# A change to a kernel

A Trainium2 kernel in raw Bass. Each change is traced through the code before it is run; then its result is given, and at the end why.

## The inputs

From the reference program:

~~~python
D_MODEL = 1024
BATCH = 1
SEQ = 512
DEPTH = 2
N_MIXERS = 2
HEAD_DIM = 64
V_DIM = 2 * HEAD_DIM
N_HEADS = D_MODEL // V_DIM
QK_WIDTH = N_HEADS * 2 * HEAD_DIM
V_WIDTH = N_HEADS * V_DIM
ROT_DIM = HEAD_DIM // 4
ROPE_THETA = 500000.0
Q_BLOCK = 128
CONV_WIDTH = 3
CONV_DIM = D_MODEL
D_FF = 4 * D_MODEL
EPS = 1e-6
N_ATTN = (DEPTH + 1) // 2
N_CONV = DEPTH // 2
N_A_LAYERS = DEPTH // 2
N_B_LAYERS = DEPTH - N_A_LAYERS
DN_ALPHA = (2 * DEPTH) ** 0.25
DN_BETA = (8 * DEPTH) ** -0.25
SSD_EXPAND = 2
SSD_D_INNER = SSD_EXPAND * D_MODEL
SSD_HEAD_DIM = 64
SSD_N_HEADS = SSD_D_INNER // SSD_HEAD_DIM
SSD_N_GROUPS = 8
SSD_HEADS_PER_GROUP = SSD_N_HEADS // SSD_N_GROUPS
SSD_D_STATE = 128
SSD_CONV = 4
SSD_CHUNK = 128
SSD_GN = SSD_N_GROUPS * SSD_D_STATE
SSD_CONV_DIM = SSD_D_INNER + 2 * SSD_GN
SSD_IN_DIM = 2 * SSD_D_INNER + 2 * SSD_GN + SSD_N_HEADS
SSD_DT_MIN = 0.001
SSD_DT_MAX = 0.1
MLA_N_HEADS = D_MODEL // 128
MLA_Q_RANK = 384
MLA_KV_RANK = 256
MLA_NOPE = 128
def setup_inputs(seed=0):
    out = dict(first_inputs(seed))
    for name, value in second_inputs(seed + 1).items():
        if name != "x":
            out[name + "_2"] = value
    return out
def setup_inputs(seed=0):
    import zlib
    import numpy as np
    out = dict(_drawn_inputs(seed))
    spreads = {}
    factors = {'attn_lambda_q2': 8.0,
     'norm_mlp_post': 3.092,
     'ssd_conv_b_2': 8.0,
     'ssd_D_2': 8.0,
     'ssd_norm_g_2': 8.0,
     'kv_norm_g_2': 8.0,
     'kv_up_k_2': 3.083,
     'q_down_proj_2': 2.676,
     'q_norm_g_2': 8.0,
     'q_up_proj_2': 2.731,
     'ffn_conv_b_2': 6.678}
    for name, (base, spread) in spreads.items():
        noise = np.random.default_rng([zlib.crc32(name.encode()), seed]).standard_normal(out[name].shape)
        drawn = base * np.exp(spread * noise) if base else spread * noise
        out[name] = __import__('jax').numpy.asarray(drawn.astype(out[name].dtype))
    for name, factor in factors.items():
        out[name] = (out[name] * factor).astype(out[name].dtype)
    return out
~~~

## The kernel

This version passes the check below. Parts that the changes do not touch are left out, as marked.

~~~python
import math
from contextlib import ExitStack, contextmanager
import numpy as np
import concourse.bass as bass
from concourse import mybir
F32 = mybir.dt.float32
F32R = mybir.dt.float32r
I32 = mybir.dt.int32
ACT = mybir.ActivationFunctionType
ALU = mybir.AluOpType
AX_X = mybir.AxisListType.X
P = 128
T = 512
TB = T // P
D = 1024
DT_ = D // P
HEADS = 8
NEG = -float(2 ** 100)
SEED = 8
# ... lines 20 to 23 left out
HALF_ROT = 8
# ... lines 25 to 30 left out
GROUPS = 8
# ... lines 32 to 36 left out
FFN_T = FFN // P
FFN_HALVES = (10, 12)
MLA_NOPE, MLA_ROPE = 128, 64
# ... lines 40 to 47 left out
    at, n = {}, 0
# ... lines 49 to 52 left out
        at[name] = n
# ... lines 54 to 56 left out
    at, n = {}, 0
    for name, k in (("ident", P), ("ones", P), ("rot2", P), ("causal", P), ("mask", P),
                    ("cos", T), ("sin", T)):
        at[name] = n
# ... lines 61 to 65 left out
        self.first = None
# ... lines 67 to 73 left out
        self.slot, self.k, self.width, self.source, self.use, self.freed = slot, k, width, source, use, freed
# ... lines 75 to 77 left out
def program(nc, a, out, sections=SECTIONS):
    ctx = ExitStack()
    V, NV = vector_columns()
    C, NC = constant_columns()
    def sb(name, shape, dt=F32):
        return ctx.enter_context(nc.sbuf_tensor(name, shape, dt))
    xT = sb("xT", [P, DT_, T])
    acc = sb("acc", [P, DT_, T])
# ... lines 86 to 89 left out
    hh = sb("hh", [P, DT_, T], F32R)
    hl = sb("hl", [P, DT_, T], F32R)
# ... lines 92 to 105 left out
    ln = sb("ln", [P, 16])
    ps = ctx.enter_context(nc.psum_tensor("ps", [P, 8, T], F32))
    ident, ones = con[:, C["ident"]:C["ident"] + P], con[:, C["ones"]:C["ones"] + P]
    rot2 = con[:, C["rot2"]:C["rot2"] + P]
    ident_r, mask_r = cr[:, 0:P], cr[:, P:2 * P]
    causal = con[:, C["causal"]:C["causal"] + P].rearrange("p (a t) -> p a t", a=1).to_broadcast([P, 2, P])
    running = nc.dram_tensor("running", (SSD_H, RUN_W), F32, kind="Internal").ap()
    stat4, rstd4, half4 = sm[:, 0:4], sm[:, 4:8], sm[:, 8:12]
    lam = sm[:, 12:13]
    mx, nm, den, inv = sm[:, 16:24], sm[:, 24:32], sm[:, 32:40], sm[:, 40:48]
    oss, ovar, orstd = sm[:, 48:52], sm[:, 52:56], sm[:, 56:60]
    subg = sm[:, 60:61]
# ... lines 118 to 124 stand in the diff
        landed = [new(f"landed{k}") for k in range(RING)]
        hi_done = new("hi_done")
        lo_done = new("lo_done")
        multiplied = new("multiplied")
        gathered = new("gathered")
        sq_sum = new("sq_sum")
        shifted = new("shifted")
        ln_small = new("ln_small")
# ... lines 133 to 137 left out
        cross_stat = new("cross_stat")
        cross_var = new("cross_var")
        cross_rstd = new("cross_rstd")
        cross_bc = new("cross_bc")
# ... lines 142 to 154 left out
        normed = new("normed")
        x_new = new("x_new")
        h_hi = new("h_hi")
        h_lo = new("h_lo")
# ... lines 159 to 239 left out
        z_silu = new("z_silu")
# ... lines 241 to 270 left out
    def v(name, j=0):
        if isinstance(j, int):
            return vec[:, V[name] + j:V[name] + j + 1]
        return vec[:, bass.ds(j + V[name], 1)]
# ... lines 275 to 296 left out
    for section in sections:
# ... lines 298 to 307 left out
        elif section.startswith("mlp"):
            layer = int(section[-1])
# ... lines 310 to 313 left out
        elif section.startswith("ffn"):
            layer = int(section[-1])
# ... lines 316 to 367 left out
        st.first = len(slabs)
# ... lines 369 to 379 left out
    def load_slabs(sp, first, end, behind=None):
        for n, slab in enumerate(slabs[first:end], first):
# ... lines 382 to 385 left out
            to = stg[:, slab.slot, 0:slab.k * slab.width].rearrange("p (k c) -> p k c", k=slab.k)
# ... lines 387 to 391 left out
    class Split:
        def __init__(self):
            self.hi_next = self.lo_next = 0
        def hi(self, act, end):
            while self.hi_next < min(end, len(slabs)):
# ... lines 397 to 399 left out
                act.activation(wh[:, slab.slot, w], stg[:, slab.slot, w], ACT.Copy).then_inc(s.hi_done, 1)
                self.hi_next += 1
        def lo(self, pool, end):
            while self.lo_next < min(end, len(slabs)):
                slab = slabs[self.lo_next]
                pool.wait_ge(s.hi_done, self.lo_next + 1)
                w = slice(0, slab.k * slab.width)
                pool.tensor_tensor(wl[:, slab.slot, w], stg[:, slab.slot, w], wh[:, slab.slot, w].bitcast(F32),
                                   ALU.subtract).then_inc(s.lo_done, 1)
                self.lo_next += 1
    split = Split()
# ... lines 411 to 437 left out
    def multiply_together(pe, st, parts, i, h):
        for pos, _ in parts:
            pe.wait_ge(s.lo_done, st.at(pos, i) + 1)
        for j in range(DT_):
            h.ready(pe, j)
            for pos, po in parts:
                slot, width = slabs[st.at(pos, i)].slot, slabs[st.at(pos, i)].width
                w = slice(j * width, j * width + po.shape[0])
                end = product(pe, po, wh[:, slot, w], wl[:, slot, w], hh[:, j, :], hl[:, j, :], j == 0, j == DT_ - 1)
# ... lines 447 to 452 left out
    def tally(name, n):
        tallies[name] = tallies.get(name, 0) + n
        return tallies[name] - n
    class Dense:
        def __init__(self, st, xh, xl, parts, ready, kind, gather=None, from_parts=False, tail=0):
            self.gather, self.from_parts, self.tail = gather, from_parts, tail
            self.shift = gather == "sums"
            self.st, self.xh, self.xl, self.parts, self.ready, self.kind = st, xh, xl, parts, ready, kind
            self.tiles = len(st.slabs) // parts
            self.ring = 4 if tail else min(self.tiles, 4)
            self.bank = 4 if parts > 1 or (self.tiles > 4 and not tail) else 0
            self.full = DT_ - tail
            self.before = acc_before[0]
# ... lines 466 to 472 stand in the diff
        def order(self):
            return [(n, n // self.tiles, n % self.tiles) for n in range(self.full)]
        early, rows, ahead = 0, {}, False
        def part(self, pe, n, end):
            self.rows = dict(self.rows)
# ... lines 478 to 481 left out
            for j in range(j0, end):
                w = slice(j * P, (j + 1) * P)
# ... lines 484 to 486 left out
        def begin(self, count, banks, ahead=False):
# ... lines 488 to 509 left out
        def tensor(self, pe):
            st = self.st
            for n, i, t in self.order()[self.early:]:
                if n not in self.rows:
                    pe.wait_ge(s.acc_done, SEED + self.before + self.bank_user(n))
# ... lines 515 to 532 left out
        def scalar(self, act):
# ... lines 534 to 536 left out
            for n, i, t in self.order():
                hi_after(act, st, (t + 1) * self.parts - 1, i)
                if self.gather == "squares":
                    act.wait_ge(s.acc_done, n + (SEED + self.before + 1))
                    act.wait_ge(s.sq_sum, n + (SEED + self.g0))
# ... lines 542 to 635 left out
        def shifted_gpsimd(self, pool):
            def low(n):
                lo_after(pool, self.st, (n % self.tiles + 1) * self.parts - 1, n // self.tiles)
# ... lines 639 to 657 left out
        def evict(self, dve, n, po, cols=slice(0, T)):
# ... lines 659 to 666 left out
        def vector(self, dve):
# ... lines 668 to 672 left out
            for j, i, t in self.order():
# ... lines 674 to 683 left out
                if self.gather:
                    dve.wait_ge(s.acc_sq, j + (self.sq0 + 1))
                    src = tmp[:, 4 + j % 2, :]
# ... lines 687 to 692 left out
        def done(self, eng, j):
            eng.wait_ge(s.acc_done, SEED + self.before + j + 1)
    tiles_before = [0]
    hidden_before = [0]
    class Up:
# ... lines 698 to 713 left out
        ahead, more = 4, 2
        first = 4
# ... lines 716 to 749 left out
    def half_columns(half):
        return slice(half * T // 2, (half + 1) * T // 2)
    class Reduction:
# ... lines 753 to 755 left out
        def __init__(self, n, width, eps, bank, bank_in=7, squares=None):
# ... lines 757 to 768 left out
        def stat(self, pe, j):
            pe.wait_ge(s.stat_in, self.q0 + j + 1)
            src = tmp[:, 4 + j % 2, :]
# ... lines 772 to 824 left out
    class Plain:
        gain = None
# ... lines 827 to 894 left out
    class Crossing:
        STAT, SPREAD = (5, 9)
# ... lines 897 to 913 left out
        def number(self, half, n):
            return half * len(self.tail) + n - self.tail[0]
        def tail_products(self, pe, half):
            d = self.dense
            st, cols = d.st, half_columns(half)
# ... lines 919 to 938 left out
        def bank_free(self, pe, half, n):
            d = self.dense
            users = [m + 1 for m in range(d.full) if d.bank_of(m) == self.bank[half, n]]
            pe.wait_ge(s.acc_done, SEED + d.before + max(users, default=1))
            if d.shift and d.parts == 1 and not d.ahead:
                for k in range(d.full - 2, d.full):
                    if self.bank[half, n] == 5 + k % 2:
                        pe.wait_ge(s.sq_sum, SEED + d.g0 + k + 2)
        def head_products(self, pe, half):
            parts = self.next.head(pe)
            cols = half_columns(half)
# ... lines 950 to 952 left out
            first = self.next.first if half == 1 else len(parts)
            for some in (parts[:first], parts[first:]):
                for j in range(DT_ if some else 0):
                    pe.wait_ge(s.h_lo, self.then.h + half * DT_ + j + 1)
                    for k, po in some:
                        slab = slabs[k]
                        w = slice(j * slab.width, j * slab.width + po.shape[0])
                        end = product(pe, po[:, cols], wh[:, slab.slot, w], wl[:, slab.slot, w], hh[:, j, cols],
                                      hl[:, j, cols], j == 0, j == DT_ - 1)
                        if half == 1 and j == DT_ - 1:
                            end.then_inc(s.multiplied, 1)
                    if some[0] is parts[0]:
                        yield j
                    elif j == 2:
                        self.next.turn_in(pe)
        def tensor(self, pe):
            for _ in self.tail_products(pe, 0):
                pass
# ... lines 971 to 987 stand in the diff
            bank, cols, k = self.bank[half, n], half_columns(half), self.number(half, n)
            act.wait_ge(s.tail_acc, self.e0 + k + 1)
            act.activation(ps[:, bank, cols], acc[:, n, cols], ACT.Square).then_inc(s.acc_sq, 1)
        def scalar(self, act):
            split.hi(act, self.split_at + self.ahead())
# ... lines 993 to 996 left out
            for j in range(DT_):
                self.high(act, 0, j)
                if j == (1 if self.next else 0):
                    self.tail_square(act, 1, DT_ - 1)
            if self.next:
                split.hi(act, self.split_at + self.ahead() + 1)
            for j in range(DT_):
                self.high(act, 1, j)
            if self.next:
                split.hi(act, self.split_at + self.ahead() + self.next.more)
        def ahead(self):
            return self.next.ahead if self.next else 0
        def tail_out(self, dve, half, n):
            d, k = self.dense, self.number(half, n)
            if half == 0:
                dve.wait_ge(s.tail_mm, self.m0 + k + 1)
            else:
                wait_product(dve, d.st, (n % d.tiles + 1) * d.parts - 1, n // d.tiles)
            cols = half_columns(half)
            d.evict(dve, n, ps[:, self.bank[half, n], cols], cols).then_inc(s.tail_acc, 1)
        def tail_sum(self, dve, half, n):
            k, cols = self.number(half, n), half_columns(half)
            dve.wait_ge(s.acc_sq, self.q0 + k + 1)
            dve.wait_ge(s.sq_sum, self.a0 + k)
            room = self.squares[:, cols]
            dve.tensor_tensor(room, room, ps[:, self.bank[half, n], cols], ALU.add).then_inc(s.sq_sum, 1)
        def vector(self, dve):
            for n in self.tail:
# ... lines 1025 to 1039 stand in the diff
                            self.tail_sum(dve, 1, n)
                        self.tail_out(dve, 1, DT_ - 1)
                    if half == 0 and j == total:
# ... lines 1043 to 1051 stand in the diff
            pool.wait_ge(s.cross_var, self.v1 + half + 1)
            pool.tensor_tensor(rstd4[:, b], stat4[:, b], half4[:, b], ALU.pow).then_inc(s.cross_rstd, 1)
        def low(self, eng, half, j):
            cols = half_columns(half)
            eng.wait_ge(s.h_hi, self.then.h + half * DT_ + j + 1)
# ... lines 1057 to 1064 stand in the diff
            pool.wait_ge(s.h_lo, self.then.h + 1)
            for j in range(1, DT_):
                self.low(pool, 0, j)
                if j == 3:
                    self.power(pool, 1)
            split.lo(pool, self.split_at + self.ahead() + 1)
            for j in range(DT_):
                self.low(pool, 1, j)
            split.lo(pool, self.split_at + self.ahead() + self.next.more)
        def done(self, eng, j, half=1):
            eng.wait_ge(s.x_new, self.x + half * DT_ + j + 1)
    class SquareCrossing(Crossing):
        squares = gather
        def __init__(self, gain, layer, dense, then, factor=None):
            super().__init__(gain, layer, dense, then())
            self.factor = factor
            self.s1, self.v1, self.b1 = tally("cross_stat", 2), tally("cross_var", 2), tally("cross_bc", 2)
            self.n = tally("norm", 2 * DT_)
        def stat(self, pe, half):
            bank = self.bank[half, DT_ - 1]
            pe.wait_ge(s.sq_sum, self.a0 + self.number(half, DT_ - 1) + 1)
# ... lines 1086 to 1088 left out
            end.then_inc(s.cross_stat, 1)
        def spread(self, pe, half):
            bank = self.bank[half, DT_ - 1]
            pe.wait_ge(s.cross_rstd, self.r0 + half + 1)
            for b in (2 * half, 2 * half + 1):
                end = pe.transpose(ps[:, bank, b * P:(b + 1) * P], rstd4[:, b:b + 1].to_broadcast([P, P]), ident)
            end.then_inc(s.cross_bc, 1)
        def source(self, j):
            return acc[:, j, :] if self.then.gain else xT[:, j, :]
        def high(self, act, half, j):
            cols = half_columns(half)
# ... lines 1100 to 1109 stand in the diff
            sums = ps[:, self.bank[half, DT_ - 1], half * T // 2 + 2 * half:half * T // 2 + 2 * half + 2]
            if self.factor:
                self.factor.wait_factor(dve)
                dve.scalar_tensor_tensor(stat4[:, b], sums, 1.0 / D, r_four[:, b], ALU.mult,
                                         ALU.add).then_inc(s.cross_var, 1)
            else:
                dve.tensor_scalar(stat4[:, b], sums, 1.0 / D, EPS, ALU.mult, ALU.add).then_inc(s.cross_var, 1)
        def first(self, dve, half, j):
            cols = half_columns(half)
            if j == 0:
                dve.wait_ge(s.cross_bc, self.b1 + half + 1)
            room = ps[:, self.scratch, 256 * (j % 2):256 * (j % 2) + 256]
            dve.scalar_tensor_tensor(room, acc[:, j, cols], v(self.gain, self.layer * DT_ + j),
                                     ps[:, self.bank[half, DT_ - 1], cols], ALU.mult, ALU.mult).then_inc(s.normed, 1)
        def second(self, dve, half, j):
            cols, k = half_columns(half), half * DT_ + j
            room = ps[:, self.scratch, 256 * (j % 2):256 * (j % 2) + 256]
            dve.wait_ge(s.normed, self.n + k + 1)
            dve.tensor_tensor(xT[:, j, cols], xT[:, j, cols], room, ALU.add).then_inc(s.x_new, 1)
    class LayerCrossing(Crossing):
        squares = gather2
        def __init__(self, gain, bias, layer, dense, last=False):
# ... lines 1132 to 1138 stand in the diff
            tally("gathered", dense.summed())
            self.h = 0 if last else self.then.h
        def bank_free(self, pe, half, n):
            super().bank_free(pe, half, n)
            if self.dense.parts == 1 and (half, n) == (1, DT_ - 1):
                pe.wait_ge(s.shifted, self.dense.sh0 + DT_)
        def stat(self, pe, half):
            n0 = half * T // 2
            parts = [(gather, 0)] + [(acc[:, n, :], 0) for n in range(self.dense.summed(), DT_)] + [(gather2, 2)]
            pe.wait_ge(s.gathered, self.f1)
            for k, (src, to) in enumerate(parts):
                if k == 1:
                    pe.wait_ge(s.tail_acc, self.e0 + self.number(half, DT_ - 1) + 1)
                if src is gather2:
                    pe.wait_ge(s.sq_sum, self.a0 + self.number(half, DT_ - 1) + 1)
                for b in range(2):
                    c = n0 + b * P
# ... lines 1156 to 1170 stand in the diff
        def source(self, j):
# ... lines 1172 to 1182 stand in the diff
        def variance(self, dve, half):
            dve.wait_ge(s.cross_stat, self.s1 + half + 1)
# ... lines 1185 to 1211 stand in the diff
    SCORE = {(c, 3): (c, 0) for c in range(2)} | {(c, 2): (2 + c, 0) for c in range(2)}
    SCORE |= {(c, 0): (2 + c, 384) for c in range(2)} | {(c, 1): (4, 256 * c) for c in range(2)}
    def score_place(h, c, b):
        return (6, 0) if (c, b) == (1, 1) and 0 < h < HEADS - 1 else SCORE[c, b]
    POFF = {0: 0, 1: 128, 2: 384, 3: 768}
    def attended(eng_transpose, src, done):
        for kt in (0, 1, 3, 2):
            bank, off = TRI[kt]
            for b in range(kt, TB):
                end = eng_transpose(ps[:, bank, off + (b - kt) * P:off + (b - kt + 1) * P],
                                    src[:, POFF[b] + kt * P:POFF[b] + (kt + 1) * P], ident)
            if kt != 1:
                end.then_inc(done, 1)
    class DiffAttention:
        V_, Q_, K_, A_ = 8, 9, 10, 11
# ... lines 1227 to 1233 left out
        def rows(self, pe, h, c, j0, j1):
            number = self.st.at(c, h)
            slot = slabs[number].slot
            pe.wait_ge(s.lo_done, number + 1)
# ... lines 1238 to 1285 left out
        def rotate(self, sp, h, c):
# ... lines 1287 to 1291 left out
            for base in (0, 64):
                for half in range(2):
                    to, src = (slice(base + x * HALF_ROT, base + (x + 1) * HALF_ROT) for x in (half, 1 - half))
# ... lines 1295 to 1306 left out
        def tensor(self, pe):
            def norm(j):
# ... lines 1309 to 1355 left out
        def exps(self, act, h):
            for n, b in enumerate(ORDER):
                act.wait_ge(s.negmax, 4 * h + MAXED[b])
                for c in range(2):
                    bank, off = score_place(h, c, b)
                    w = (b + 1) * P
                    act.activation(self.prob[c][:, POFF[b]:POFF[b] + w], ps[:, bank, off:off + w], ACT.Exp,
                                   bias=nm[:, 2 * n + c:2 * n + c + 1], scale=64 ** -0.5,
# ... lines 1364 to 1422 left out
        def softmax(self, dve, h):
# ... lines 1424 to 1432 left out
            for n, b in enumerate(ORDER):
                r = slice(POFF[b], POFF[b] + (b + 1) * P)
                i0, i1 = inv[:, 2 * n:2 * n + 1], inv[:, 2 * n + 1:2 * n + 2]
# ... lines 1436 to 1518 left out
    class ShortConv:
# ... lines 1520 to 1537 left out
        ahead, more = 4, 2
        first = 3
        def head(self, pe):
            return [(self.st.at(n, 0), ps[:, n, :]) for n in range(3)]
        def scalar(self, act):
            for j in range(DT_):
                act.wait_ge(s.stat_used, SEED + self.h.red.s0 + j - 1)
                act.activation(ps[:, 6 + j % 2, :], xT[:, j, :], ACT.Square).then_inc(s.stat_in, 1)
            for i in loop(act, 4):
                for u in range(2):
                    if i == 0 and u == 0:
                        split.hi(act, self.st.at(2, 1))
                        self.h.red.ready(act)
                        act.activation(self.r, ps[:, 7, :], ACT.Copy).then_inc(s.conv_factor, 1)
                        act.activation(self.r_squared, ps[:, 7, :], ACT.Square).then_inc(s.conv_factor, 1)
                    act.wait_ge(s.conv_u, 2 * i + (SEED + u + 1))
                    act.activation(tmp[:, 3 * u + 2, :], tmp[:, 3 * u + 1, :], ACT.Copy,
                                   scale=v("conv_w", 16 + 2 * i + u)).then_inc(s.conv_scaled, 1)
                    hi_after(act, self.st, 3 * u + 1, i)
                    act.wait_ge(s.gated, 2 * i + (SEED + u + 1))
                    act.activation(tile(bh, 2 * i + u), tmp[:, 3 * u, :], ACT.Copy).then_inc(s.hid_hi, 1)
# ... lines 1559 to 1579 left out
        def vector(self, dve):
# ... lines 1581 to 1583 left out
            for i in loop(dve, 4):
                for u in range(2):
# ... lines 1586 to 1604 left out
                    dve.tensor_tensor(tile(bl, 2 * i + u), t0, tile(bh, 2 * i + u).bitcast(F32),
                                      ALU.subtract).then_inc(s.hid_lo, 1)
# ... lines 1607 to 1609 left out
    class GatedUp:
        def __init__(self, st, layer, tile0, h):
            self.fresh = tile0 == 0
            self.st, self.w0, self.b0, self.h = st, layer * 3 * 2 * FFN_T + tile0, layer * 2 * FFN_T + tile0, h
            self.before = tally("ffn_bank", 4 * st.iters)
            self.n = tally("ffn_tiles", 2 * st.iters)
# ... lines 1616 to 1622 stand in the diff
        def taps(self, n, tap, i, u):
            return v("ffn_w", 2 * i + (self.w0 + tap * 2 * FFN_T + n * FFN_T + u))
        def tensor(self, pe):
            for i in loop(pe, self.st.iters, int(self.fresh)):
                for t in range(4):
                    pe.wait_ge(s.conv_read, 4 * i + (SEED + self.before + t - 3))
                    multiply(pe, self.st, t, i, ps[:, t, :], hh, hl, 0)
        def scalar(self, act):
            for i in loop(act, self.st.iters):
                for u in range(2):
                    act.wait_ge(s.hid_lo, 2 * i + (self.hid + u - 1))
                    for n in range(2):
                        wait_product(act, self.st, 2 * u + n, i)
                        act.activation(tmp[:, 3 * u + n, :], ps[:, 2 * u + n, :], ACT.Identity,
                                       bias=v("ffn_b", 2 * i + (self.b0 + n * FFN_T + u)),
                                       scale=self.taps(n, 2, i, u)).then_inc(s.ffn_scaled, 1)
                        hi_after(act, self.st, 2 * u + n, i)
                    act.wait_ge(s.conv_read, 4 * i + (SEED + self.before + 2 * u + 1))
                    act.activation(tmp[:, 3 * u + 2, :], tmp[:, 3 * u, :], ACT.Tanh, scale=0.5).then_inc(s.ffn_gate, 1)
                    act.wait_ge(s.ffn_hidden, 2 * i + (self.n + u + 1))
                    act.activation(tile(bh, 2 * i + u), tmp[:, 3 * u + 1, :], ACT.Copy).then_inc(s.hid_hi, 1)
        def vector(self, dve):
            for i in loop(dve, self.st.iters):
                for u in range(2):
# ... lines 1647 to 1660 left out
                    dve.tensor_tensor(tile(bl, 2 * i + u), value, tile(bh, 2 * i + u).bitcast(F32),
                                      ALU.subtract).then_inc(s.hid_lo, 1)
        def gpsimd(self, pool):
            lo_stage(pool, self.st)
    class Latents:
# ... lines 1666 to 1668 left out
        scale = (MLA_NOPE + MLA_ROPE) ** -0.5
# ... lines 1670 to 1676 left out
        def tensor(self, pe):
# ... lines 1678 to 1685 left out
            number = self.st.at(5, 0)
            slab = slabs[number]
            pe.wait_ge(s.lo_done, number + 1)
# ... lines 1689 to 1709 left out
        ahead, more = 4, 2
        first = 4
# ... lines 1712 to 1819 left out
    class LatentAttention:
        QN, QR, KN, A_ = 8, 9, 10, 12
        V_ = (11, 15)
# ... lines 1823 to 1826 left out
        scale = (MLA_NOPE + MLA_ROPE) ** -0.5
# ... lines 1828 to 1838 left out
        def number(self, kind, n):
            st, pos, i = self.weights(kind, n)
            return st.at(pos, i)
# ... lines 1842 to 1849 left out
        def project_value(self, pe, p):
            if p:
                pe.wait_ge(s.m_rope, 3 * p + 1)
            number = self.number("value", p)
# ... lines 1854 to 1936 left out
        def exps(self, act, h):
            for n, b in enumerate((3, 2, 0, 1)):
# ... lines 1939 to 1941 left out
                act.activation(self.prob[:, POFF[b]:POFF[b] + w], ps[:, bank, off:off + w], ACT.Exp,
                               bias=nm[:, n:n + 1], scale=Latents.q_scale[:, b:b + 1],
# ... lines 1944 to 1962 left out
        def value_views(self):
            for n, bank in enumerate(self.V_BANK):
                for e in range(2):
                    src = ps[:, bank, :].rearrange("p (b e c) -> p b e c", b=2, e=2)[:, :, e, :]
                    to = [x[:, self.V_[e], n * 256:(n + 1) * 256].rearrange("p (b c) -> p b c", b=2) for x in (bh, bl)]
# ... lines 1968 to 2016 left out
        def low(self, dve, h, n, t, src):
            dve.wait_ge(s.m_hi, 2 * h + n + 1)
            dve.tensor_tensor(bl[:, t, :], src, bh[:, t, :].bitcast(F32), ALU.subtract).then_inc(s.m_lo, 1)
# ... lines 2020 to 2072 left out
    class StepSizes:
# ... lines 2074 to 2077 left out
        ahead, more = 4, 1
        first = 2
# ... lines 2080 to 2082 left out
        def turn_in(self, pe):
            pe.wait_ge(s.dt_done, 1)
            for r in range(TB):
                end = pe.transpose(ps[:, 5, r * SSD_H:(r + 1) * SSD_H], acc[0:SSD_H, 0, r * P:(r + 1) * P],
                                   ident[0:SSD_H, 0:SSD_H])
            end.then_inc(s.cum_t, 1)
# ... lines 2089 to 2153 left out
    class Ssd:
# ... lines 2155 to 2166 left out
        def project(self, pe, i, pos, ready=None):
# ... lines 2168 to 2172 left out
            elif pos in (1, 2):
                pe.wait_ge(s.z_silu, 2 * j + (SEED + pos - 2))
# ... lines 2175 to 2188 left out
        def spread_sums(self, sp, j, pair):
            for k in (2 * pair, 2 * pair + 1):
# ... lines 2191 to 2195 left out
                sp.dma_start(self.decay[k].rearrange("p a t -> p (a t)")[:, 0:RUN_W],
                             running[h:h + 1, :].to_broadcast([P, RUN_W])).then_inc(s.decay_in[pair], 16)
# ... lines 2198 to 2219 left out
        def turn_x(self, pe, i):
            j = i + self.g0
            for c in range(TB):
                for p in range(2):
# ... lines 2224 to 2226 left out
                    end = pe.transpose(ps[:, 3 + c // 2, o:o + P], x[:, c * P:(c + 1) * P], ident)
                if c % 2:
                    end.then_inc(s.x_nat, 1)
        def tensor(self, pe):
            out = self.out.together(pe)
            def fill(steps):
                for _ in range(steps):
                    next(out, None)
            def body(i, group, ahead, norm=False):
# ... lines 2236 to 2239 left out
                if ahead and i + self.g0:
                    self.project(pe, i + 1, 0)
                if norm:
                    self.group_spread(pe, i - 1)
                for k in range(HPG):
# ... lines 2245 to 2252 stand in the diff
                    self.turn_x(pe, i + 1)
                    self.project(pe, i + 1, 5)
                if group and ahead:
                    self.group_sums(pe, i)
            if self.i0 == 0:
                self.project(pe, 0, 3)
                self.project(pe, 0, 4, lambda j: self.steps.turn_back(pe) if j == 1 else None)
                self.project(pe, 0, 5)
                self.steps.turn(pe)
# ... lines 2262 to 2273 stand in the diff
                fill(2)
                self.group_spread(pe, 3)
            else:
                self.out.part(pe, 3, 6)
                self.group_sums(pe, 3)
# ... lines 2279 to 2282 left out
        def scaled(self, act, i, n):
            j = i + self.g0
            wait_product(act, self.st, n, i - self.i0)
            if j and n == 0:
                act.wait_ge(s.bc_lo, 2 * j - 1)
            elif j and n == 2:
                act.wait_ge(s.sc_silu, 4 * j - 1)
            elif j:
                act.wait_ge(s.z_silu, 2 * j + (SEED + n // 2 - 1))
            act.activation(tmp[:, 1 + n, :], ps[:, self.bank_of(i, n), :], ACT.Identity, bias=self.conv_col(i, n, 4),
                           scale=self.conv_col(i, n, 3)).then_inc(s.sc_scaled, 1)
# ... lines 2294 to 2301 left out
        def bc_high(self, act, i, n):
# ... lines 2303 to 2305 left out
            act.activation(bh[:, self.B_ + n, :], tmp[:, 1 + n, :], ACT.Copy).then_inc(s.bc_hi, 1)
        def z_gates(self, act, i, n):
            wait_product(act, self.st, 4 + n, i - self.i0)
# ... lines 2309 to 2314 left out
        def x_copy(self, act, i):
            for c in range(2):
                act.wait_ge(s.x_nat, 2 * (i + self.g0) + c + 1)
                act.activation(self.x_turned[:, c, :], ps[:, 3 + c, :], ACT.Copy).then_inc(s.x_copied, 1)
        def head_exps(self, act, j, k):
# ... lines 2320 to 2322 left out
            for r in range(TB):
# ... lines 2324 to 2326 left out
                act.activation(e, e, ACT.Exp, bias=neg_cum[:, c:c + 1]).then_inc(s.e_done, 1)
        def y_copy(self, act, i, p):
# ... lines 2329 to 2331 left out
            act.activation(self.y[p], ps[:, 6, :], ACT.Copy).then_inc(s.y_copied, 1)
# ... lines 2333 to 2622 left out
    class Finish:
        def __init__(self, waits):
            self.waits = waits
        def sync(self, sp):
            for half in range(2):
                cols = half_columns(half)
# ... lines 2629 to 2637 left out
    for n, section in enumerate(sections):
# ... lines 2639 to 2660 left out
        elif section.startswith("mlp"):
            layer = int(section[-1])
            norm = h
            for half in range(2):
                up, down = st_mlp[layer, half]
                hid = hidden_before[0]
                first = add(Up(up, h, norm=half == 0))
# ... lines 2668 to 2747 left out
    at, n = vector_columns()
# ... lines 2749 to 2777 left out
    at, n = constant_columns()
# ... lines 2779 to 2795 left out
        for half in range(2):
# ... lines 2797 to 2817 left out
~~~

## The check

Each version is built for the chip and then run in the instruction-level simulator with its race detector on. The run must end, and the outputs must be finite and agree with the reference within bounds. A version can fail by a data race, a semaphore race, a deadlock, NaN or inf, wrong values, a read of memory that it has not written, or a refusal by the build. The simulator fills memory that was never written with NaN and refuses most reads of bytes that still belong to an earlier tile. The race detector takes semaphore waits and drains, with what follows from them, as order. Queue order serves between TensorE's matmuls and transposes, except in the row-tile case below; on another engine it does not order a compute instruction's write after an earlier compute instruction's read, whatever the distance. It also counts as data races, when nothing orders them, two engines on one PSUM bank and 32-partition quadrant, reads included; two matmuls from different row tiles of one tiling mode into one bank and quadrant; and two Pool instructions in which different Q7 cores both read or both write the same 16 partitions, the cores being counted from each operand's start partition. A wait on an engine's compute instruction covers its earlier compute instructions. Most reads of SBUF or PSUM bytes last written under another tensor's name are refused, padding included.

## Change 1, to the kernel above

~~~diff
--- before.py
+++ after.py
@@ -118,7 +118,7 @@
     gather, gather2 = cb[:, 2, :], cb[:, 1, :]
     r_two, r_four, r_sum = fac[:, 0:4], fac[:, 4:8], fac[:, 8:12]
     lam2 = sm[:, 61:63]
-    half_mean, shift_left, shift_sq, shift_scaled = (ln[:, 4 * k:4 * k + 4] for k in range(4))
+    half_mean, shift_left, shift_sq = (ln[:, 4 * k:4 * k + 4] for k in range(3))
     def new(name):
         return ctx.enter_context(nc.semaphore(name))
     class s:
@@ -466,7 +466,7 @@
             acc_before[0] += self.full
             if self.shift:
                 self.f0, self.sh0 = next_tally("gathered"), tally("shifted", DT_)
-                self.v0 = {x: tally(x, 3) for x in ("cross_stat", "cross_var", "cross_bc")}
+                self.v0 = {x: tally(x, n) for x, n in (("cross_stat", 3), ("cross_var", 3), ("cross_bc", 5))}
                 self.sum_bank = 3 if parts > 1 else 7
             self.g0 = tally("sq_sum", self.full + 1 + 2 * tail) if gather else 0
             self.sq0 = tally("acc_sq", self.full + 2 * tail) if gather else 0
@@ -971,17 +971,22 @@
             for n, _ in enumerate(self.tail_products(pe, 1)):
                 if n == self.STAT:
                     self.stat(pe, 0)
+                if n == self.STAT + 2:
+                    self.spread_mean(pe, 0)
                 if n == self.SPREAD:
                     self.spread(pe, 0)
             pe.wait_ge(s.acc_done, SEED + self.dense.before + self.dense.full)
             if not self.next:
                 self.stat(pe, 1)
+                self.spread_mean(pe, 1)
                 self.spread(pe, 1)
                 return
             for half in range(2):
                 for j in self.head_products(pe, half):
                     if half == 0 and j == 1:
                         self.stat(pe, 1)
+                    if half == 0 and j == 2:
+                        self.spread_mean(pe, 1)
                     if half == 0 and j == 4:
                         self.spread(pe, 1)
         def tail_square(self, act, half, n):
@@ -1025,15 +1030,19 @@
                 self.tail_out(dve, 0, n)
                 self.tail_sum(dve, 0, n)
             self.variance(dve, 0)
-            self.scaled(dve, 0)
+            for j in range(self.early_firsts):
+                self.first(dve, 0, j)
             for n in self.tail[:-1]:
                 self.tail_out(dve, 1, n)
             for half in range(2):
                 for j in range(DT_):
-                    self.first(dve, half, j)
+                    if half or j >= self.early_firsts:
+                        self.first(dve, half, j)
                     if half == 0 and j == 1 and self.next:
-                        self.low(dve, 0, 0)
+                        self.first_low(dve)
                     self.second(dve, half, j)
+                    if half == 0 and j == 0 and self.next:
+                        self.first_value(dve)
                     out, total, factor = (1, 2, 5) if self.next else (0, 1, 3)
                     if half == 0 and j == out:
                         for n in self.tail[:-1]:
@@ -1043,9 +1052,8 @@
                         self.tail_sum(dve, 1, DT_ - 1)
                     if half == 0 and j == factor:
                         self.variance(dve, 1)
-                if half == 0:
-                    self.scaled(dve, 1)
-        def scaled(self, dve, half):
+        early_firsts = 0
+        def spread_mean(self, pe, half):
             pass
         def power(self, pool, half):
             b = slice(2 * half, 2 * half + 2)
@@ -1057,8 +1065,13 @@
             eng.tensor_tensor(hl[:, j, cols], self.source(j)[:, cols], hh[:, j, cols].bitcast(F32),
                               ALU.subtract).then_inc(s.h_lo, 1)
         def gpsimd(self, pool):
-            split.lo(pool, self.split_at + self.ahead())
-            self.power(pool, 0)
+            if self.dense.ahead:
+                split.lo(pool, self.split_at + self.ahead() - 1)
+                self.power(pool, 0)
+                split.lo(pool, self.split_at + self.ahead())
+            else:
+                split.lo(pool, self.split_at + self.ahead())
+                self.power(pool, 0)
             if not self.next:
                 self.power(pool, 1)
                 return
@@ -1100,10 +1113,23 @@
             act.wait_ge(s.x_new, self.x + half * DT_ + j + 1)
             if self.then.gain:
                 g = v(self.then.gain, self.then.layer * DT_ + j)
+                if half == 0 and j == 0:
+                    act.activation(hh[:, j, cols], xT[:, j, cols], ACT.Copy, scale=g).then_inc(s.h_hi, 1)
+                    return
                 act.activation(hh[:, j, cols], xT[:, j, cols], ACT.Copy, scale=g)
                 act.activation(acc[:, j, cols], xT[:, j, cols], ACT.Copy, scale=g).then_inc(s.h_hi, 1)
             else:
                 act.activation(hh[:, j, cols], xT[:, j, cols], ACT.Copy).then_inc(s.h_hi, 1)
+        def first_value(self, dve):
+            pass
+        def first_low(self, dve):
+            if not self.then.gain:
+                self.low(dve, 0, 0)
+                return
+            cols = half_columns(0)
+            dve.wait_ge(s.h_hi, self.then.h + 1)
+            dve.scalar_tensor_tensor(hl[:, 0, cols], xT[:, 0, cols], v(self.then.gain, self.then.layer * DT_),
+                                     hh[:, 0, cols].bitcast(F32), ALU.mult, ALU.subtract).then_inc(s.h_lo, 1)
         def variance(self, dve, half):
             dve.wait_ge(s.cross_stat, self.s1 + half + 1)
             b = slice(2 * half, 2 * half + 2)
@@ -1132,7 +1158,8 @@
             super().__init__(gain, layer, dense, None if last else Plain())
             self.bias = bias
             self.s1, self.v1, self.b1 = (dense.v0[x] + 1 for x in ("cross_stat", "cross_var", "cross_bc"))
-            self.n, self.l0 = tally("norm", 4 * DT_), tally("ln_small", 6)
+            self.n, self.c0 = tally("norm", 2 * DT_), tally("shifted", 2 * DT_)
+            self.l0 = tally("ln_small", 4)
             self.f1 = dense.f0 + dense.summed()
             if dense.ahead:
                 self.STAT, self.SPREAD = 11, 15
@@ -1156,15 +1183,20 @@
                     end = pe.matmul(self.sums(half, to + b), src[:, c:c + P], ones[:, 0:1],
                                     start=k == 0 and b == 0, stop=k > len(parts) - 3, skip_group_check=True)
             end.then_inc(s.cross_stat, 1)
+        early_firsts = 2
+        def spread_half(self, pe, half, src, at):
+            bank = self.bank[half, DT_ - 1]
+            for b in range(2):
+                c = 2 * half + b
+                end = pe.transpose(ps[:, bank, at * T // 2 + b * P:at * T // 2 + (b + 1) * P],
+                                   src[:, c:c + 1].to_broadcast([P, P]), ident)
+            return end
+        def spread_mean(self, pe, half):
+            pe.wait_ge(s.ln_small, self.l0 + 2 * half + 1)
+            self.spread_half(pe, half, shift_left, 1 - half).then_inc(s.cross_bc, 1)
         def spread(self, pe, half):
-            bank = self.bank[half, DT_ - 1]
-            pe.wait_ge(s.ln_small, self.l0 + 3 * half + 3)
-            for src, at in ((rstd4, half), (shift_scaled, 1 - half)):
-                for b in range(2):
-                    c = 2 * half + b
-                    end = pe.transpose(ps[:, bank, at * T // 2 + b * P:at * T // 2 + (b + 1) * P],
-                                       src[:, c:c + 1].to_broadcast([P, P]), ident)
-            end.then_inc(s.cross_bc, 1)
+            pe.wait_ge(s.cross_rstd, self.r0 + half + 1)
+            self.spread_half(pe, half, rstd4, half).then_inc(s.cross_bc, 1)
         def sums(self, half, first, count=1):
             bank, at = 6 if self.dense.parts > 1 else self.bank[0, DT_ - 2] if half else 0, T // 2 + 4 * half + first
             return ps[:, bank, at:at + count]
@@ -1172,11 +1204,20 @@
             return xT[:, j, :]
         def high(self, act, half, j):
             cols, k = half_columns(half), half * DT_ + j
-            act.wait_ge(s.normed, self.n + 2 * k + 2)
+            act.wait_ge(s.normed, self.n + k + 1)
             g, b = v(self.gain, self.layer * DT_ + j), v(self.bias, self.layer * DT_ + j)
             if self.next:
                 act.activation(hh[:, j, cols], acc[:, j, cols], ACT.Identity, bias=b, scale=g).then_inc(s.h_hi, 1)
+                if k == 0:
+                    return
             act.activation(xT[:, j, cols], acc[:, j, cols], ACT.Identity, bias=b, scale=g).then_inc(s.x_new, 1)
+        def first_value(self, dve):
+            cols = half_columns(0)
+            g, b = v(self.gain, self.layer * DT_), v(self.bias, self.layer * DT_)
+            dve.wait_ge(s.normed, self.n + 1)
+            dve.tensor_scalar(xT[:, 0, cols], acc[:, 0, cols], g, b, ALU.mult, ALU.add).then_inc(s.x_new, 1)
+        def first_low(self, dve):
+            self.low(dve, 0, 0)
         def low(self, eng, half, j):
             self.done(eng, j, half)
             super().low(eng, half, j)
@@ -1185,27 +1226,25 @@
             b = slice(2 * half, 2 * half + 2)
             dve.tensor_scalar(shift_left[:, b], self.sums(half, 0, 2), 1.0 / D, None, ALU.mult)\
                 .then_inc(s.ln_small, 1)
-            dve.wait_ge(s.ln_small, self.l0 + 3 * half + 1)
-            dve.tensor_tensor(shift_sq[:, b], shift_left[:, b], shift_left[:, b], ALU.mult).then_inc(s.ln_small, 1)
-            dve.wait_ge(s.ln_small, self.l0 + 3 * half + 2)
+            dve.wait_ge(s.ln_small, self.l0 + 2 * half + 1)
+            dve.scalar_tensor_tensor(shift_sq[:, b], self.sums(half, 0, 2), 1.0 / D, shift_left[:, b], ALU.mult,
+                                     ALU.mult).then_inc(s.ln_small, 1)
+            dve.wait_ge(s.ln_small, self.l0 + 2 * half + 2)
             dve.scalar_tensor_tensor(stat4[:, b], self.sums(half, 2, 2), 1.0 / D, shift_sq[:, b], ALU.mult,
                                      ALU.subtract).then_inc(s.cross_var, 1)
-        def scaled(self, dve, half):
-            b = slice(2 * half, 2 * half + 2)
-            dve.wait_ge(s.cross_rstd, self.r0 + half + 1)
-            dve.tensor_tensor(shift_scaled[:, b], shift_left[:, b], rstd4[:, b], ALU.mult).then_inc(s.ln_small, 1)
         def first(self, dve, half, j):
-            cols = half_columns(half)
             if j == 0:
-                dve.wait_ge(s.cross_bc, self.b1 + half + 1)
-            m = acc[:, j, cols]
-            dve.tensor_tensor(m, m, ps[:, self.bank[half, DT_ - 1], cols], ALU.mult).then_inc(s.normed, 1)
+                dve.wait_ge(s.cross_bc, self.b1 + 2 * half + 1)
+            m = acc[:, j, half_columns(half)]
+            dve.tensor_tensor(m, m, ps[:, self.bank[half, DT_ - 1], half_columns(1 - half)],
+                              ALU.subtract).then_inc(s.shifted, 1)
         def second(self, dve, half, j):
             cols, k = half_columns(half), half * DT_ + j
             m = acc[:, j, cols]
-            dve.wait_ge(s.normed, self.n + 2 * k + 1)
-            dve.tensor_tensor(m, m, ps[:, self.bank[half, DT_ - 1], half_columns(1 - half)],
-                              ALU.subtract).then_inc(s.normed, 1)
+            if j == 0:
+                dve.wait_ge(s.cross_bc, self.b1 + 2 * half + 2)
+            dve.wait_ge(s.shifted, self.c0 + k + 1)
+            dve.tensor_tensor(m, m, ps[:, self.bank[half, DT_ - 1], cols], ALU.mult).then_inc(s.normed, 1)
     ORDER = (3, 2, 0, 1)
     SCORED = {3: (1, 2), 2: (5, 6), 0: (5, 6), 1: (8, 8)}
     MAXED = {3: 1, 2: 3, 0: 3, 1: 4}
@@ -1616,7 +1655,9 @@
             self.hid = hidden_before[0]
             hidden_before[0] += 2 * st.iters
         ahead, more = 4, 2
-        first = 4
+        first = 3
+        def turn_in(self, pe):
+            pass
         def head(self, pe):
             pe.wait_ge(s.conv_read, SEED + self.before)
             return [(self.st.at(t, 0), ps[:, t, :]) for t in range(4)]
@@ -2245,8 +2286,12 @@
                     if ahead and (i + self.g0 or k):
                         self.project(pe, i + 1, k + 1)
                     if group and not ahead:
+                        if k == 0:
+                            pe.wait_ge(s.z_silu, SEED + 2 * GROUPS)
                         fill((2, 2, 1, 1)[k])
                     if group:
+                        if self.i0 and i == 0 and k == 1:
+                            self.before.done(pe, DT_ - 1)
                         if k % 2:
                             self.outputs(pe, i, k // 2)
                 if ahead:
@@ -2262,12 +2307,10 @@
                 self.project(pe, 1, 0)
                 self.turn_x(pe, 0)
             else:
-                self.before.done(pe, DT_ - 1)
+                self.before.done(pe, DT_ - 2)
             body(0, True, True)
             for i in loop(pe, 3, 1):
                 body(i, True, True, True)
-            if self.i0:
-                pe.wait_ge(s.z_silu, SEED + 2 * GROUPS)
             body(3, True, self.i0 == 0, True)
             if self.i0 == 0:
                 pe.wait_ge(s.x_copied, 2 * (self.g0 + 4) + 2)
~~~

### Trace

1. The diff in order.
   - `shift_scaled` is dropped from `ln`.
   - `cross_bc` is tallied 5 instead of 3.
   - `Crossing.tensor` calls `spread_mean` after `stat`: at yield STAT+2 for half 0, at j == 2 of the head or back to back for half 1.
   - `vector` issues `early_firsts` firsts before the half-1 `tail_out` calls, and adds `first_value` and `first_low`.
   - `gpsimd` may raise `rstd4` one slab earlier.
   - `SquareCrossing.high` skips the `acc` write for tile 0, half 0.
   - `LayerCrossing` splits the spread into mean and rstd, subtracts first and multiplies second. It touches `shifted`, `normed`, `ln_small`, `cross_bc` and bank `self.bank[half, 7]`.
   - `GatedUp.first` becomes 3, with an empty `turn_in`.
   - `Ssd` moves its `done` and `z_silu` waits.

2. Tallies. `cross_bc` gets one increment for the Dense, then mean 0, rstd 0, mean 1, rstd 1: 5 in all. `b1 = v0 + 1`, so the values after these are b1+1 to b1+4. `first` waits b1+2·half+1 (b1+1, b1+3) and `second` waits b1+2·half+2 (b1+2, b1+4). `ln_small` has two increments per variance, 4 in all; `spread_mean` waits l0+1 and l0+3. `shifted` gains 16 after the Dense's 8, and `normed` gains 16, matching `tally("norm", 2 * DT_)`. The counts agree.

3. Arithmetic. Formerly x·r − mean·r, now (x − mean)·r. `shift_sq` is sums/D · mean = mean², and `stat4` subtracts it. The new `scalar_tensor_tensor` has one PSUM tensor and one SBUF tensor, which VectorE may take. The eps term is not in these lines, before or after. The algebra holds.

4. `x_new` order. For k = 0 with a next section, ACT returns early and VectorE's `first_value` raises x+1. Could ACT's tile 1 increment arrive first? ACT's `high(0, 1)` waits normed n+2, raised by `second(0, 1)`, queued on VectorE after `first_value`. A wait on an engine's compute instruction covers its earlier compute instructions, so x+1 precedes x+2. With no next section ACT still writes tile 0 and `first_value` is not called. Closed.

5. `SquareCrossing` tile 0. `first_low` waits `h_hi` h+1 and forms xT·g − hh without `acc`. Pool `low` starts at j = 1. Whether later code reads `acc[:, 0, 0:256]` lies in lines left out. The printed low path is covered.

6. Reuse of the bank before `spread_mean(0)`. It writes `ps[bank[0,7], 256:512]`. Could the square or its sum still be on that bank? It waits l0+1, raised by `variance(0)`, which VectorE issues after the last `tail_sum(0, 7)`; that sum waited `acc_sq` from ACT. Both accesses are therefore over. Closed by `pe.wait_ge(s.ln_small, self.l0 + 2 * half + 1)`.

7. What happens between the two spreads of one half? Half 1 with `next` None is printed whole: `self.stat(pe, 1)`, `self.spread_mean(pe, 1)`, `self.spread(pe, 1)`. `spread_mean(1)` transposes into `ps[bank[1,7], 0:256]` and raises `cross_bc` to b1+3. `spread(1)` then waits `cross_rstd` r0+2 and transposes into `ps[bank[1,7], 256:512]`, raising b1+4. VectorE's `first(1, 0)` waits only b1+3 and reads `ps[bank[1,7], half_columns(0)]`, columns 0:256 of that bank, on all 128 partitions.

8. Does anything order `spread(1)` before `first(1, 0)`? VectorE's earlier waits include b1+1 and b1+2 for half 0, `shifted`, `tail_acc` inputs, `acc_sq`, `sq_sum`, `ln_small` and `cross_stat` s1+2. None follows from the rstd transposes of half 1. Does anything order the read before the write? `spread(1)` needs r0+2 from Pool's `power(1)`, which needs `cross_var` v1+2 from `variance(1)`. VectorE issues that at j == 3 of half 0, long before `first(1, 0)`. There is no wait on `shifted`. Neither direction is closed. Disjoint columns do not help: the Trainium skill's PSUM page says a TensorE write and a VectorE read on one bank and quadrant collide whichever columns they use.

9. The same for half 0. `early_firsts = 2`: `first(0, 0)` and `first(0, 1)` wait b1+1 and read `ps[bank[0,7], 256:512]`. PE goes on with tail products and at yield SPREAD (9 or 15) writes `ps[bank[0,7], 0:256]` after waiting only `cross_rstd` r0+1. That value comes from `variance(0)`, queued before the two firsts. The printed `bank_free` waits are on `acc_done`, `sq_sum`, and `shifted` up to sh0+8, which equals c0 and so covers no first of the crossing. The body of `tail_products` is left out and might hold another wait, but step 7 does not depend on it. Firsts j ≥ 2 follow `second(0, 0)`, whose b1+2 wait orders them after the spread, so only the two early ones are exposed.

10. Half 1 with a next section. `spread_mean(1)` is at j == 2 and `spread(1)` at j == 4. The head waits `h_lo` for half-0 tiles up to 4, which stem from `second(0, 4)`, earlier than `first(1, 0)`. Those waits order nothing against the half-1 read either.

11. The removed combined increment. Before, both pairs of transposes preceded one `cross_bc` increment, and every read of their results waited for it. The split removes that cover for `first` only; `second` keeps it with b1+4.

12. `GatedUp` and `Ssd`. With `first = 3`, `parts[3:]` runs t = 3 after the others and `turn_in` exists. In `Ssd`, the `z_silu` wait still precedes `fill` in `body(3)` when `ahead` is false. `done(pe, DT_ - 1)` now comes at k == 1 of the first body; the bank it guards is in omitted lines.

13. Pool. The earlier `power(0)` still waits `cross_var`, and the extra `split.lo` calls are monotone with `lo_next`. No cycle appears: `spread_mean` needs only `variance`, which needs `stat`.

14. Weighing. Values and counts look right, and no deadlock shows. The PSUM bank shared by the rstd transposes and the mean-subtracting reads is unordered, on the fully printed path of the last crossing and very likely on half 0 of each `LayerCrossing`. The detector counts this as a data race whatever the timing. The forecast is a PSUM bank race between TensorE's `spread` and VectorE's `first`.

Verdict before the run: it fails with a data race (chance of passing: 10 in 100).

### Result

The version failed with a data race.

~~~text
PsumBankConflict: PSUM bank conflict (core 0): PE WRITE(ps) and the earlier DVE READ(ps) both use PSUM bank 5, partitions 0-31, and nothing orders them: the earlier instruction is DVE instruction #1280 and engine PE is only synchronized with DVE instructions through #1278.
Prior Instruction I-8468 : DVE TensorTensor out=[dt.float32@acc_set+512:[[4096, 128], [1, 256]]] in=[dt.float32@acc_set+512:[[4096, 128], [1, 256]], dt.float32@ps_set+2816:[[4096, 128], [1, 256]]] op=AluOpType.subtract  update:S[shifted]++1
Current Instruction I-18794 :  PE Matmult wait:S[cross_rstd]>=10 out=[dt.float32@ps_set+2560:[[4096, 128], [1, 128]]] in=[dt.float32@con_set:[[512, 128], [1, 128]], dt.float32@sm_set+4:[[64, 128], [0, 128]]] start_tensor_calc=True stop_tensor_calc=True is_transpose=True tile_size=(128, 128) tile_position=(0, 0) 
~~~

## Trying a fix

Step 9 found this fault: the PE write at `ps` 2560 is bank 5, column 0, from `rstd4` with `cross_rstd` >= 10. DVE #1280 is `first(0, 1)`, reading 2816; PE is covered only through #1278. Steps 7 and 8 give half 1's same gap.

~~~diff
--- before.py
+++ after.py
@@ -1197,4 +1197,6 @@
         def spread(self, pe, half):
             pe.wait_ge(s.cross_rstd, self.r0 + half + 1)
+            if half == 0:
+                pe.wait_ge(s.shifted, self.c0 + self.early_firsts)
             self.spread_half(pe, half, rstd4, half).then_inc(s.cross_bc, 1)
         def sums(self, half, first, count=1):
@@ -1235,5 +1237,5 @@
         def first(self, dve, half, j):
             if j == 0:
-                dve.wait_ge(s.cross_bc, self.b1 + 2 * half + 1)
+                dve.wait_ge(s.cross_bc, self.b1 + 3 * half + 1)
             m = acc[:, j, half_columns(half)]
             dve.tensor_tensor(m, m, ps[:, self.bank[half, DT_ - 1], half_columns(1 - half)],
~~~

For half 0, `spread` waits for both early subtractions, which need only the earlier `spread_mean`, so no cycle arises. Later firsts follow the b1+2 wait. For half 1, `first` waits b1+4, after both spreads; their producers never need it. Counts stay unchanged. The main risk is a second fault in the moved `Ssd` waits or in left-out readers of `acc` that the first stop hid. Chance of passing: 80 in 100.

The patched version passed the check.

The run confirms the repaired order in the simulator; the patched version was not run on a chip. The patch cures the fault in both directions: in half 0 the rstd transposes follow the two early subtractions, and in half 1 every subtraction follows both spreads. It gives up the overlap of those transposes with the early firsts, and the mean-only start of half 1. The half-1 hunk was not tested alone.

## Why change 1 failed

The deciding rule is in the check's text and the Trainium skill's PSUM page: TensorE writing and VectorE reading one bank and quadrant collide even at disjoint columns. Before the change, a single `cross_bc` increment came after both pairs of transposes, and every read of their results waited for it. After it, the two early subtractions of half 0 start on the mean increment, while `spread(0)` waits only for `cross_rstd`, which follows `variance(0)` and neither subtraction. When such accesses overlap on a chip, the error is raised and reads mostly return wrong data.

The trace in hindsight. The forecast was right. Step 9 decided it. The result settles its doubt whether left-out `tail_products` lines hold another wait: none covers the reported read. Step 14 called half 0 only "very likely" and led with the last crossing's half 1; the message reports half 0. The half-1 race of steps 7, 8 and 10 was not run to a report, but the printed waits support it, and the patched version closes it with a wait for `b1 + 4`. Steps 5, 9 and 12 rested partly on left-out lines.

To carry over. When one increment that covered several PSUM writes is split so that readers start after the first write, check that each later write is ordered against those reads or goes to another bank or quadrant, since disjoint columns of one bank and quadrant still collide.
